# Start-up of the first block: order of constant loads, gate projection, normalisation, u split and stores, and group 1's z projection from unnormalised input

A Trainium2 kernel in Tile, reviewed for correctness before it was run.

## The reference

~~~python
import math
import jax, jax.numpy as jnp
from jax import lax
import numpy as np
D_MODEL = 1024
BATCH = 1
SEQ = 2048
DEPTH = 1
N_META = 16
D_SSD = D_MODEL
SSD_HEAD_DIM = 64
SSD_HEADS = D_SSD // SSD_HEAD_DIM
SSD_GROUPS = 4
SSD_STATE = 128
SSD_CONV_K = 4
SSD_CHUNK = 128
SSD_CONV_DIM = D_SSD + 2 * SSD_GROUPS * SSD_STATE
GLA_HEADS = 4
GLA_DK = D_MODEL // 2
GLA_DV = D_MODEL
GLA_HEAD_K = GLA_DK // GLA_HEADS
GLA_HEAD_V = GLA_DV // GLA_HEADS
GLA_GATE_RANK = 16
GLA_GATE_TEMP = 16.0
GLA_CHUNK = 64
N_BRANCH = 2
D_BRANCH = D_MODEL
IN_WIDTHS = (
    D_SSD,
    SSD_CONV_DIM,
    SSD_HEADS,
    GLA_DK,
    GLA_DK,
    GLA_DV,
    GLA_DV,
    GLA_GATE_RANK,
    N_BRANCH * D_MODEL,
)
N_IN = sum(IN_WIDTHS)
EPS = 1e-6
kernel_name = "hybrid_ssd_gla_gated_merge"
def rmsnorm(x, w):
    xf = x.astype(jnp.float32)
    y = xf * lax.rsqrt(jnp.mean(xf * xf, axis=-1, keepdims=True) + EPS)
    return (y * w).astype(x.dtype)
def split_cols(t, widths):
    out, start = [], 0
    for w in widths:
        out.append(t[..., start:start + w])
        start += w
    return out
def causal_depthwise_conv(x, w, b):
    k = w.shape[0]
    out = lax.conv_general_dilated(
        x, w[:, None, :].astype(x.dtype), window_strides=(1,), padding=[(k - 1, 0)],
        dimension_numbers=('NWC', 'WIO', 'NWC'), feature_group_count=x.shape[-1])
    return out + b
def ssd_chunked(x, dt, a, bmat, cmat, chunk, state0):
    b, l, h, p = x.shape
    n = bmat.shape[-1]
    nc = l // chunk
    xc = x.reshape(b, nc, chunk, h, p)
    bc = bmat.reshape(b, nc, chunk, h, n)
    cc = cmat.reshape(b, nc, chunk, h, n)
    dtc = dt.reshape(b, nc, chunk, h)
    da = (dt * a.astype(jnp.float32)).reshape(b, nc, chunk, h).transpose(0, 3, 1, 2)
    da_cum = jnp.cumsum(da, axis=-1)
    causal = jnp.tril(jnp.ones((chunk, chunk), dtype=bool))
    seg = da_cum[..., :, None] - da_cum[..., None, :]
    decay = jnp.exp(jnp.where(causal, seg, -jnp.inf))
    scores = jnp.einsum('bzthn,bzshn->bhzts', cc, bc)
    y_diag = jnp.einsum('bhzts,bzsh,bzshp->bzthp', scores * decay, dtc, xc)
    decay_to_end = jnp.exp(da_cum[..., -1:] - da_cum)
    states = jnp.einsum('bzshn,bhzs,bzsh,bzshp->bzhpn', bc, decay_to_end, dtc, xc)
    chunk_decay = jnp.exp(da_cum[..., -1])
    def step(s, inp):
        st, dec = inp
        return dec[..., None, None] * s + st, s
    final, prev = lax.scan(step, state0,
                           (states.transpose(1, 0, 2, 3, 4), chunk_decay.transpose(2, 0, 1)))
    prev = prev.transpose(1, 0, 2, 3, 4)
    y_off = jnp.einsum('bzthn,bzhpn,bhzt->bzthp', cc, prev, jnp.exp(da_cum))
    return (y_diag + y_off).reshape(b, l, h, p), final
def gla_chunked(q, k, v, log_a, chunk, state0):
    b, l, h, dk = q.shape
    nc = l // chunk
    def to_chunks(t):
        return t.reshape(b, nc, chunk, h, t.shape[-1]).transpose(1, 0, 3, 2, 4)
    qc, kc, vc = to_chunks(q), to_chunks(k), to_chunks(v)
    gc = jnp.cumsum(to_chunks(log_a).astype(jnp.float32), axis=3)
    causal = jnp.tril(jnp.ones((chunk, chunk), dtype=bool))[:, :, None]
    def step(s, inp):
        qi, ki, vi, gi = inp
        o_inter = jnp.einsum('bhtk,bhkv->bhtv', qi * jnp.exp(gi), s)
        rel = gi[:, :, :, None, :] - gi[:, :, None, :, :]
        rel = jnp.exp(jnp.where(causal, rel, -jnp.inf))
        att = jnp.einsum('bhtk,bhsk,bhtsk->bhts', qi, ki, rel)
        o_intra = jnp.einsum('bhts,bhsv->bhtv', att, vi)
        g_last = gi[:, :, -1]
        k_dec = ki * jnp.exp(g_last[:, :, None, :] - gi)
        s_new = jnp.exp(g_last)[..., None] * s + jnp.einsum('bhsk,bhsv->bhkv', k_dec, vi)
        return s_new, o_inter + o_intra
    final, o = lax.scan(step, state0, (qc, kc, vc, gc))
    return o.transpose(1, 0, 3, 2, 4).reshape(b, l, h, vc.shape[-1]), final
def hybrid_layer(hres, norm_w, w_in, conv_w, conv_b, dt_bias, a_log, d_skip, ssd_norm_w,
                 gla_gate_w2, gla_gate_b, gla_norm_w, w_branch, w_out):
    b, l, _ = hres.shape
    m = N_META
    u = rmsnorm(hres, norm_w)
    proj = jnp.einsum('bld,dn->bln', u, w_in)
    z, xbc, dt_raw, q, k, v, g_gla, a_lr, merge_g = split_cols(proj, IN_WIDTHS)
    xbc = jax.nn.silu(causal_depthwise_conv(xbc, conv_w, conv_b))
    xs, bm, cm = split_cols(xbc, (D_SSD, SSD_GROUPS * SSD_STATE, SSD_GROUPS * SSD_STATE))
    xs = xs.reshape(b, l, SSD_HEADS, SSD_HEAD_DIM)
    rep = SSD_HEADS // SSD_GROUPS
    bm = jnp.repeat(bm.reshape(b, l, SSD_GROUPS, SSD_STATE), rep, axis=2)
    cm = jnp.repeat(cm.reshape(b, l, SSD_GROUPS, SSD_STATE), rep, axis=2)
    dt = jax.nn.softplus((dt_raw + dt_bias).astype(jnp.float32))
    a = -jnp.exp(a_log.astype(jnp.float32))
    s0 = jnp.zeros((b, SSD_HEADS, SSD_HEAD_DIM, SSD_STATE), jnp.float32)
    y_m, s_m = ssd_chunked(xs[:, :m], dt[:, :m], a, bm[:, :m], cm[:, :m], N_META, s0)
    y_r, _ = ssd_chunked(xs[:, m:], dt[:, m:], a, bm[:, m:], cm[:, m:], SSD_CHUNK, s_m)
    y = jnp.concatenate([y_m, y_r], axis=1) + d_skip[:, None] * xs
    y = y.reshape(b, l, D_SSD) * jax.nn.silu(z)
    y_ssd = rmsnorm(y.reshape(b, l, SSD_GROUPS, D_SSD // SSD_GROUPS),
                    ssd_norm_w.reshape(SSD_GROUPS, -1)).reshape(b, l, D_SSD)
    q = q.reshape(b, l, GLA_HEADS, GLA_HEAD_K) * (GLA_HEAD_K ** -0.5)
    k = k.reshape(b, l, GLA_HEADS, GLA_HEAD_K)
    v = v.reshape(b, l, GLA_HEADS, GLA_HEAD_V)
    gate_logit = jnp.einsum('blr,rk->blk', a_lr, gla_gate_w2) + gla_gate_b
    log_a = (jax.nn.log_sigmoid(gate_logit.astype(jnp.float32)) / GLA_GATE_TEMP)
    log_a = log_a.reshape(b, l, GLA_HEADS, GLA_HEAD_K)
    st0 = jnp.zeros((b, GLA_HEADS, GLA_HEAD_K, GLA_HEAD_V), jnp.float32)
    o_m, st_m = gla_chunked(q[:, :m], k[:, :m], v[:, :m], log_a[:, :m], N_META, st0)
    o_r, _ = gla_chunked(q[:, m:], k[:, m:], v[:, m:], log_a[:, m:], GLA_CHUNK, st_m)
    o = rmsnorm(jnp.concatenate([o_m, o_r], axis=1), gla_norm_w)
    y_gla = o.reshape(b, l, GLA_DV) * jax.nn.silu(g_gla)
    branches = jnp.stack([y_ssd.astype(y_gla.dtype), y_gla], axis=2)
    branch_proj = jnp.einsum('blnc,ncd->blnd', branches, w_branch)
    gates = jax.nn.sigmoid(merge_g.reshape(b, l, N_BRANCH, D_MODEL))
    merged = jnp.sum(gates * branch_proj, axis=2)
    return hres + jnp.einsum('bld,de->ble', merged, w_out)
def setup_inputs(seed: int = 0) -> dict:
    key = jax.random.key(seed)
    ks = jax.random.split(key, 16)
    f32 = jnp.float32
    nrm = jax.random.normal
    x = nrm(ks[0], (BATCH, SEQ, D_MODEL), f32)
    meta_tokens = nrm(ks[1], (N_META, D_MODEL), f32)
    norm_w = 1.0 + 0.02 * nrm(ks[2], (DEPTH, D_MODEL), f32)
    w_in = nrm(ks[3], (DEPTH, D_MODEL, N_IN), f32) * D_MODEL ** -0.5
    conv_w = nrm(ks[4], (DEPTH, SSD_CONV_K, SSD_CONV_DIM), f32) * SSD_CONV_K ** -0.5
    conv_b = 0.02 * nrm(ks[5], (DEPTH, SSD_CONV_DIM), f32)
    dt_init = jnp.exp(jax.random.uniform(ks[6], (DEPTH, SSD_HEADS), f32,
                                         minval=math.log(1e-3), maxval=math.log(1e-1)))
    dt_bias = dt_init + jnp.log(-jnp.expm1(-dt_init))
    a_log = jnp.log(jax.random.uniform(ks[7], (DEPTH, SSD_HEADS), f32, minval=1.0, maxval=16.0))
    d_skip = 1.0 + 0.1 * nrm(ks[8], (DEPTH, SSD_HEADS), f32)
    ssd_norm_w = 1.0 + 0.02 * nrm(ks[9], (DEPTH, D_SSD), f32)
    gla_gate_w2 = nrm(ks[10], (DEPTH, GLA_GATE_RANK, GLA_DK), f32) * GLA_GATE_RANK ** -0.5
    gla_gate_b = 0.5 * nrm(ks[11], (DEPTH, GLA_DK), f32)
    gla_norm_w = 1.0 + 0.02 * nrm(ks[12], (DEPTH, GLA_HEAD_V), f32)
    w_branch = nrm(ks[13], (DEPTH, N_BRANCH, D_BRANCH, D_MODEL), f32) * D_BRANCH ** -0.5
    w_out = nrm(ks[14], (DEPTH, D_MODEL, D_MODEL), f32) * D_MODEL ** -0.5
    final_norm_w = 1.0 + 0.02 * nrm(ks[15], (D_MODEL,), f32)
    return {"x": x, "meta_tokens": meta_tokens, "norm_w": norm_w, "w_in": w_in,
            "conv_w": conv_w, "conv_b": conv_b, "dt_bias": dt_bias, "a_log": a_log,
            "d_skip": d_skip, "ssd_norm_w": ssd_norm_w, "gla_gate_w2": gla_gate_w2,
            "gla_gate_b": gla_gate_b, "gla_norm_w": gla_norm_w, "w_branch": w_branch,
            "w_out": w_out, "final_norm_w": final_norm_w}
def reference(x, meta_tokens, norm_w, w_in, conv_w, conv_b, dt_bias, a_log, d_skip, ssd_norm_w,
              gla_gate_w2, gla_gate_b, gla_norm_w, w_branch, w_out, final_norm_w):
    b = x.shape[0]
    meta = jnp.broadcast_to(meta_tokens.astype(x.dtype)[None], (b, N_META, D_MODEL))
    h = jnp.concatenate([meta, x], axis=1)
    for i in range(DEPTH):
        h = hybrid_layer(h, norm_w[i], w_in[i], conv_w[i], conv_b[i], dt_bias[i], a_log[i],
                         d_skip[i], ssd_norm_w[i], gla_gate_w2[i], gla_gate_b[i], gla_norm_w[i],
                         w_branch[i], w_out[i])
    return rmsnorm(h, final_norm_w)[:, N_META:]
_drawn_inputs = setup_inputs
def setup_inputs(seed=0):
    import zlib
    import numpy as np
    out = dict(_drawn_inputs(seed))
    spreads = {}
    factors = {'norm_w': 3.013,
     'conv_b': 19.448,
     'ssd_norm_w': 200.0,
     'gla_norm_w': 106.192,
     'final_norm_w': 23.433,
     'd_skip': 62.073}
    for name, (base, spread) in spreads.items():
        noise = np.random.default_rng([zlib.crc32(name.encode()), seed]).standard_normal(out[name].shape)
        drawn = base * np.exp(spread * noise) if base else spread * noise
        out[name] = __import__('jax').numpy.asarray(drawn.astype(out[name].dtype))
    for name, factor in factors.items():
        out[name] = (out[name] * factor).astype(out[name].dtype)
    return out
~~~

## The kernel before

This version passed the check below.

Parts that the change does not touch are left out, as marked.

~~~python
from contextlib import ExitStack, nullcontext
import concourse.bass as bass
import concourse.tile as tile
from concourse import mybir
from concourse._compat import with_exitstack
F32 = mybir.dt.float32
F32R = mybir.dt.float32r
BF16 = mybir.dt.bfloat16
U8 = mybir.dt.uint8
AF = mybir.ActivationFunctionType
ALU = mybir.AluOpType
P = 128
D = 1024
KT = 8
META = 16
BLK = 512
NCH = BLK // P
SG = 4
GH = 4
NH = 16
EPS = 1e-6
NWR = 4
NSQ = 5
NT4 = 5
NACT = 8
NC1 = 6
SPINS = 14
LEVELS = (64, 32, 16, 8, 4, 2)
NMSK = len(LEVELS) + 1
QSCALE = 128.0 ** -0.5
ITEMP = 1.0 / 16.0
T_SSD = 0
T_GLA = 16
T_GATE = 32
@with_exitstack
def trunk_kernel(ctx: ExitStack, tc: tile.TileContext, xm, xmt, w_feat, w_tok, w_zm, w_br, w_o,
                 cf32, cmsk, pvec, fnw, hvec, gw2, out):
    nc = tc.nc
    seq = xm.shape[0] - META
    nblk = seq // BLK
    cnt = [0]
    def mk(pool, shape, dt, tag, bufs=None, **kw):
        cnt[0] += 1
        if bufs is not None:
            kw["bufs"] = bufs
        return pool.tile(shape, dt, tag=tag, name=f"{tag}_{cnt[0]}", **kw)
    base = ctx.enter_context(tc.tile_pool(name="base", bufs=1))
    wdram = ctx.enter_context(tc.tile_pool(name="wdram", bufs=1, space=bass.MemoryType.DRAM))
    dpool = ctx.enter_context(tc.tile_pool(name="dpool", bufs=2, space=bass.MemoryType.DRAM))
    mhalf = base.tile([P, 4], F32, name="mhalf")
    cst = base.tile([P, 4, P], F32, name="cst")
    hgw = base.tile([P, 2], F32, name="hgw")
    end_ot = base.tile([P, NCH, 256], F32, name="end_ot")
    end_gs = [base.tile([P, BLK], F32, name=f"end_g{j}") for j in range(2)]
    nc.vector.memset(mhalf, -0.5)
    def left(name):
        return wdram.tile([P, BLK], F32, tag=name, name=name, bufs=1)
    u_left = [[left(f"u_{b}_{kt}") for kt in range(KT)] for b in range(nblk)]
    y_left = [[[left(f"y{n}_{b}_{kt}") for kt in range(KT)] for b in range(nblk)] for n in range(2)]
    HB = BLK // 2
    UNIT = 2 * BLK
    nsb = seq // UNIT
    def make_sums(pool, tag, nb, braw, sums, j, c, store):
        cs = slice(c * HB, (c + 1) * HB)
        pair = [mk(pool, [P, 512], F32, tag, bufs=nb).rearrange("p (i c) -> p i c", i=2) for _ in range(2)]
        for r, (k, t) in zip((t[:, i] for t in pair for i in range(2)), ((0, 1), (0, 0), (1, 1), (1, 0))):
            nc.sync.dma_start(r, braw(4 * k + j, t)[:, cs])
        yield
        (b12, b11), (b22, b21) = [(t[:, 0], t[:, 1]) for t in pair]
        for o, x, y in ((b11, b12, b11), (b12, b22, b12), (b22, b22, b11), (b21, b21, b22)):
            (nc.vector if store is None else nc.gpsimd).tensor_tensor(o, x, y, op=ALU.subtract)
        if store is None:
            for dst, src in zip(sums, pair):
                late_store(dst[j][:, :, cs], src, 2)
            return
        yield
        yield
        for dst, src in zip(sums, pair):
            store.dma_start(dst[j][:, :, cs], src)
    stores, step_no = {}, [0]
    def late_store(dst, src, lag=1):
        stores.setdefault(step_no[0] + lag, []).append((dst, src))
    def new_sums(name):
        return [[wdram.tile([P, 2, BLK], F32, tag=f"{name}_t{i}_{j}", name=f"{name}_t{i}_{j}", bufs=1)
                 for j in range(4)] for i in range(2)]
    def braw_u(s):
        return lambda k, t: u_left[2 * s + t][k]
    def braw_y(n, s):
        return lambda k, t: y_left[n][2 * s + t][k]
# ... lines 90 to 104 left out
    outer = ctx.enter_context(tc.tile_pool(name="outer", bufs=1))
    first = ExitStack()
    early = first.enter_context(tc.tile_pool(name="early", bufs=2))
    upools = [outer, first.enter_context(tc.tile_pool(name="upool1", bufs=1))]
    wpool = first.enter_context(tc.tile_pool(name="wpool", bufs=3))
    bpool = first.enter_context(tc.tile_pool(name="bpool", bufs=1))
    wk = first.enter_context(tc.tile_pool(name="wk", bufs=2))
    sm = first.enter_context(tc.tile_pool(name="sm", bufs=4))
    const = first.enter_context(tc.tile_pool(name="const", bufs=1))
    pj = first.enter_context(tc.tile_pool(name="pj", bufs=3, space=bass.MemoryType.PSUM))
    pt = first.enter_context(tc.tile_pool(name="pt", bufs=3, space=bass.MemoryType.PSUM))
    pc = first.enter_context(tc.tile_pool(name="pc", bufs=2, space=bass.MemoryType.PSUM))
    def bank(pool, tag):
        return mk(pool, [P, 512], F32, tag)
    ident = cst[:, 0, :]
    tri = cst[:, 1, :]
    tris = cst[:, 2:4, :]
    pv = const.tile([P, 118], F32, name="pv")
    norm_w = pv[:, 0:8]
# ... lines 124 to 129 left out
    ones_r = const.tile([P, P], F32R, name="ones_r")
    ones = ones_r.bitcast(F32)
    ones_t = mk(wk, [P, P], F32, "bt")
    nc.vector.memset(ones_t, 1.0)
    nc.scalar.activation(ones_r, ones_t, AF.Copy)
    spin_bank = mk(pc, [P, 512], F32, "pc")
    def spin(n):
        for _ in range(n):
            nc.tensor.matmul(spin_bank[:, :P], ones_t, ones_t, start=True, stop=True)
    s_ssd = const.tile([P, SG, 256], F32, name="s_ssd")
    s_gla = const.tile([P, GH, 256], F32, name="s_gla")
    tails = const.tile([P, 16, 3], F32, name="tails")
    nc.vector.memset(tails, 0.0)
    kept, unsaved, early_w = {}, [], {}
    def load_w(key, src, low=None, staging=None):
        if key in early_w:
            return early_w.pop(key)
        n = src.shape[-1]
        raw = None if key in kept else mk(*staging or (early, [P, 512], F32, "wr", NWR))[:, :n]
        hl = mk(wpool, [P, 2, 512], F32R, "whl", bufs=4)[:, :, :n]
        if raw is None:
            nc.sync.dma_start(hl.bitcast(F32), kept[key])
        else:
            if low is None:
                save(2)
            nc.sync.dma_start(raw, src)
            if u_stores and len(kept) > 2:
                nc.sync.dma_start(*u_stores.pop(0))
            def parts(eng=nc.gpsimd):
                nc.scalar.activation(hl[:, 0], raw, AF.Copy)
                eng.tensor_tensor(hl[:, 1], raw, hl[:, 0].bitcast(F32), op=ALU.subtract)
                unsaved.append((kept[key], hl.bitcast(F32)))
            kept[key] = wdram.tile([P, 2, n], F32, tag="k_" + key, name="k_" + key, bufs=1)
            if low is None:
                parts()
            else:
                low.append(parts)
        return hl[:, 0], hl[:, 1]
    def save(n):
        while len(unsaved) > n:
            nc.sync.dma_start(*unsaved.pop(0))
    def accum(ps, stat, mov, first, last, **kw):
        (sh, sl), (mh, ml) = stat, mov
        nc.tensor.matmul(ps, sh, mh, start=first, stop=False, **kw)
        nc.tensor.matmul(ps, sh, ml, start=False, stop=False, **kw)
        nc.tensor.matmul(ps, sl, mh, start=False, stop=last, **kw)
    def proj_feat(key, src, segs, moving, halves=range(2), pss=None):
        pss = pss or [bank(pj, "pj") for _ in segs]
        for half in halves:
            h, lo = load_w(f"{key}_{half}", src[:, half * 512:(half + 1) * 512])
            for k4 in range(4):
                kt = half * 4 + k4
                cs = slice(k4 * P, (k4 + 1) * P)
                for ps, (a, n) in zip(pss, segs):
                    accum(ps[:, :n], (h[:, cs], lo[:, cs]), moving(kt, a, n), kt == 0, kt == KT - 1)
        return pss
    def proj_tok(key, src, u, starts, banks, width=256, per=2, both=None):
        nq = KT // per
        opened = set()
        for q0 in range(0, nq, 2):
            if q0 == nq // 2:
                yield
            ws = [load_w(f"{key}_{q}", src[:, q * per * width:(q + 1) * per * width]) for q in (q0, q0 + 1)]
            for i, ((bk, ps), a) in enumerate(zip(banks, starts)):
                for k2 in range(2 * per):
                    kt = q0 * per + k2
                    h, lo = ws[k2 // per]
                    cs = slice(k2 % per * width, (k2 % per + 1) * width)
                    if both is not None and i >= NCH:
                        for part in (h, lo):
                            nc.tensor.matmul(ps[:2 * META], both[:, kt], part[:, cs], start=kt == 0 and part is h,
                                             stop=kt == KT - 1 and part is lo)
                        continue
                    accum(ps[:, :width], tuple(t[:, kt, a:a + P] for t in u),
                          (h[:, cs], lo[:, cs]), bk not in opened, kt == KT - 1, skip_group_check=True)
                    opened.add(bk)
    def halves_of(pool, tag):
        bks = [bank(pool, tag) for _ in range(2)]
        return bks, [(i // 2, bks[i // 2][:, i % 2 * 256:(i % 2 + 1) * 256]) for i in range(4)]
    def rstd_of(ssq, n, scale):
# ... lines 210 to 212 left out
        return r
    def split(h, lo, src):
        nc.scalar.activation(h, src, AF.Copy)
        nc.vector.tensor_tensor(lo, src, h.bitcast(F32), op=ALU.subtract)
    u_stores = []
    u_pools_taken = []
    def u_pair(tt):
        pair = mk(upools[len(u_pools_taken) % 2], [P, 2, KT * (META + BLK)], F32R, "u")[:, :, :KT * tt]
        u_pools_taken.append(tt)
        return [pair[:, i].rearrange("p (k t) -> p k t", k=KT) for i in range(2)]
    def scale_u(kt, xk, rbc):
        nc.vector.scalar_tensor_tensor(xk, xk, norm_w[:, kt:kt + 1], rbc, op0=ALU.mult, op1=ALU.mult)
    def to_u(b, kt, xk, uh, ul):
        m0 = 0 if b else META
        nc.scalar.activation(uh[:, kt, :m0 + BLK], xk, AF.Copy)
        if b:
            nc.scalar.dma_start(u_left[b][kt], xk[:, m0:])
        else:
            u_stores.append((u_left[b][kt], xk[:, m0:]))
        nc.vector.tensor_tensor(ul[:, kt, :m0 + BLK], xk, uh[:, kt, :m0 + BLK].bitcast(F32), op=ALU.subtract)
    msk = const.tile([P, NMSK, P], U8, name="msk")
    hv = const.tile([P, 2, NH], F32, name="hv")
    hcw = const.tile([P, 16, 4], F32, name="hcw")
    hcb = const.tile([P, 16], F32, name="hcb")
    hsw = const.tile([P, 8], F32, name="hsw")
    nega = const.tile([P, NH], F32, name="nega")
    w2 = const.tile([48, 512], F32R, name="w2")
    def const_loads():
        nc.sync.dma_start(hv, hvec)
        w2r = mk(early, [P, META + BLK], F32, "acc", bufs=4)[:48, :512]
        for i in range(3):
            nc.sync.dma_start(w2r[16 * i:16 * i + 16, :], gw2)
        nc.sync.dma_start(cst[:, 2:], cf32[:, 2:])
        mstg = mk(wk, [P, D], F32, "tok4", bufs=NT4)[:, :NMSK * P]
        nc.sync.dma_start(mstg, cmsk)
        return w2r, mstg
    def first_consts(w2r, mstg):
        nc.vector.tensor_scalar(hcw, conv_w, 0.5, None, op0=ALU.mult)
        nc.vector.tensor_scalar(hcb, conv_b, 0.5, None, op0=ALU.mult)
# ... lines 252 to 254 left out
        nc.vector.tensor_scalar(nega, nega, -1.0, None, op0=ALU.mult)
        nc.scalar.activation(w2, w2r, AF.Copy)
        nc.vector.tensor_tensor(w2[32:48], w2r[32:48], w2[32:48].bitcast(F32), op=ALU.subtract)
        nc.vector.tensor_copy(msk.rearrange("p l t -> p (l t)"), mstg)
    def first_u():
        tt = META + BLK
        uh, ul = u_pair(tt)
        pair = mk(upools[1], [P, 2, KT * (META + BLK)], F32R, "u")
        xh, xl = [pair[:, i].rearrange("p (k t) -> p k t", k=KT) for i in range(2)]
        xs = [mk(wk, [P, META + BLK], F32, "act", bufs=NACT) for _ in range(KT)]
        zw, parts = {}, []
        def fetch_x(kt):
            (nc.scalar if kt in (1, 3) else nc.sync).dma_start(xs[kt], xmt[:, kt, :tt])
        def fetch_w(kt):
            zw[kt] = load_w(f"zm_{kt}", w_zm[:, kt * 288:(kt + 1) * 288], parts, kt > 3 and (wk, [P, BLK], F32, "sq", NSQ))
        nc.scalar.dma_start(pv, pvec)
        for kt in range(KT):
            fetch_x(kt)
            if kt < 4:
                fetch_w(kt)
        sq = [mk(wk, [P, 2, META + BLK], F32, "tok4", bufs=NT4) for _ in range(KT // 2)]
        total = [sq[0][:, 0], sq[2][:, 0]]
        def part_x(kt):
            nc.scalar.activation(xh[:, kt], xs[kt], AF.Identity, scale=norm_w[:, kt:kt + 1])
            nc.vector.scalar_tensor_tensor(xl[:, kt], xs[kt], norm_w[:, kt:kt + 1], xh[:, kt].bitcast(F32),
                                           op0=ALU.mult, op1=ALU.subtract)
        def square(kt, eng):
            dst = sq[kt // 2][:, kt % 2]
            if eng is nc.scalar:
                eng.activation(dst, xs[kt], AF.Square)
            else:
                eng.tensor_tensor(dst, xs[kt], xs[kt], op=ALU.mult)
        def add_square(kt):
            t = total[kt // 4]
            nc.vector.tensor_tensor(t, t, sq[kt // 2][:, kt % 2], op=ALU.add)
        banks = [bank(*pl) for pl in [(pj, "pj")] * 3 + [(pc, "pc")] * 2]
        at = [META + c * P for c in range(NCH)] + [0]
        n = len(at)
        def zm(kt, rows=range(n)):
            h, lo = zw[kt]
            for i in rows:
                c0 = 256 if i == NCH else 0
                accum(banks[i][:, c0:288], tuple(t[:, kt, at[i]:at[i] + P] for t in (xh, xl)),
                      (h[:, c0:288], lo[:, c0:288]), kt == 0, kt == KT - 1)
        ps = bank(pt, "pt")
        def tokens(j):
            for i, a in enumerate(at):
                nc.tensor.matmul(ps[:, 2 * i:2 * i + 2], total[j][:, a:a + P], ones[:, :2],
                                 start=j == 0 and i == 0, stop=j == 1, skip_group_check=True)
        spin(SPINS)
        V, S, G = nc.vector, nc.scalar, nc.gpsimd
        for kt in range(4):
            part_x(kt)
            parts[kt](V)
            if kt:
                square(kt - 1, S)
            if kt > 1:
                add_square(kt - 1)
            zm(kt)
        for kt in range(4, KT):
            fetch_w(kt)
        save(0)
        for kt in range(4, KT):
            square(kt - 1, S)
            part_x(kt)
            parts[kt](V)
            if kt != 5:
                add_square(kt - 1)
            if kt < 6:
                zm(kt)
            if kt == 4:
                tokens(0)
        square(KT - 1, S)
        add_square(KT - 1)
        tokens(1)
        low = []
        for key in ("s0_0", "s0_1", "s1_0", "s1_1"):
            t0, half = int(key[1]), int(key[3])
            early_w[key] = load_w(key, w_feat[T_SSD + t0][:, half * 512:(half + 1) * 512], low)
        nc.sync.dma_start(cst[:, :2], cf32[:, :2])
        staged = const_loads()
        save(0)
        r = mk(sm, [P, n], F32, "rs5", bufs=1)
        nc.vector.tensor_scalar(r, ps[:, :2 * n].rearrange("p (i two) -> p i two", two=2)[:, :, 0], 1.0 / D, EPS,
                                op0=ALU.mult, op1=ALU.add)
        nc.gpsimd.tensor_tensor(r, r, mhalf[:, 0:1].to_broadcast([P, n]), op=ALU.pow)
        low[0](G)
        low[1](G)
        first_consts(*staged)
        zm(6)
        rb, rm = bank(pt, "pt"), bank(pt, "pt")
        for c in range(NCH):
            nc.tensor.matmul(rb[:, c * P:(c + 1) * P], r[:, c:c + 1].to_broadcast([P, P]), ident,
                             start=True, stop=True)
        nc.tensor.matmul(rm[:, :META], r[:META, NCH:].to_broadcast([META, P]), ident[:META, :META],
                         start=True, stop=True)
        zm(7)
        rbc = s_gla.rearrange("p h c -> p (h c)")[:, :tt]
        nc.scalar.activation(rbc[:, META:], rb, AF.Copy)
        nc.scalar.activation(rbc[:, :META], rm[:, :META], AF.Copy)
        zt = [mk(wk, [P, 3, 288], F32, "tok4", bufs=NT4) for _ in range(2)]
        zr = [zt[i // 3][:, i % 3] for i in range(n)]
        for i in range(n):
            c0 = 256 if i == NCH else 0
            nc.scalar.activation(zr[i][:, c0:], banks[i][:, c0:288], AF.Identity, scale=r[:, i:i + 1])
        def scale(kt):
            scale_u(kt, xs[kt], rbc)
        def parts_u(kt):
            to_u(0, kt, xs[kt], uh, ul)
        def moving(kt, a, n):
            return tuple(t[:, kt, a:a + n] for t in (xh, xl))
        return (uh, ul), zr, moving, rbc, scale, parts_u, low[2:]
    def load_u(b):
        row0 = META + b * BLK
        uh, ul = u_pair(BLK)
        def fetch(src):
            xt = mk(early, [P, META + BLK], F32, "acc", bufs=4)[:, :BLK]
            nc.sync.dma_start(xt, src)
            return xt
        def fetch_rows(c):
            r0 = row0 + c * P
            return [fetch(xm[r0:r0 + P, i * BLK:(i + 1) * BLK]) for i in range(2)]
        def rows_rstd(xts, n):
            ss = mk(sm, [P, 1], F32, "ss")
            s2 = mk(sm, [P, 2], F32, "ss2")
            for i, xt in enumerate(xts):
                nc.scalar.activation(xt, xt, AF.Square, accum_out=s2[:, i:i + 1])
            nc.vector.tensor_tensor(ss, s2[:, 0:1], s2[:, 1:2], op=ALU.add)
            r = mk(sm, [P, 1], F32, "rs1")
            nc.vector.tensor_scalar(r[:n], ss[:n], 1.0 / D, EPS, op0=ALU.mult, op1=ALU.add)
            nc.gpsimd.tensor_tensor(r[:n], r[:n], mhalf[:n, 0:1], op=ALU.pow)
            return r
        rs = []
        rows = fetch_rows(0)
        yield
        for c in range(NCH):
            got, rows = rows, fetch_rows(c + 1) if c + 1 < NCH else None
            rs.append(rows_rstd(got, P))
            yield
        rb = bank(pt, "pt")
        for c in range(NCH):
            nc.tensor.matmul(rb[:, c * P:(c + 1) * P], rs[c].to_broadcast([P, P]), ident, start=True, stop=True)
        rbc = mk(early, [P, 3 + META + BLK], F32, "cin")[:, :BLK]
        nc.scalar.activation(rbc, rb, AF.Copy)
        cols = [fetch(xmt[:, kt, row0:row0 + BLK]) for kt in range(2)]
        yield
        for kt in range(KT):
            if kt + 2 < KT:
                cols.append(fetch(xmt[:, kt + 2, row0:row0 + BLK]))
            xk = cols[kt]
            scale_u(kt, xk, rbc)
            to_u(b, kt, xk, uh, ul)
            yield
        return uh, ul
    next_u = {}
    def fetch_u(b):
        next_u[b] = yield from load_u(b)
    class Block:
        pass
# ... lines 414 to 432 left out
    def dt_chain(o, psd):
# ... lines 434 to 437 left out
        def low_rank():
            for i in range(nck):
                nc.scalar.activation(
                    o.alr[:, i].rearrange("p (r c) -> p r c", c=16),
                    psd[i][:, 272:288].unsqueeze(1).to_broadcast([P, 3, 16]), AF.Copy)
        x = t80("dx")
        for i in range(nck):
# ... lines 445 to 460 left out
        nc.vector.tensor_tensor(ln, ln, e, op=ALU.subtract)
        dt = tkd[:, :nck]
        nc.vector.scalar_tensor_tensor(dt, x, 0.0, ln, op0=ALU.max, op1=ALU.add)
        nc.vector.tensor_tensor(x, dt, nega.unsqueeze(1).to_broadcast([P, nck, NH]), op=ALU.mult)
        yield
        ps = bank(pt, "pt")
# ... lines 467 to 481 left out
        if m0:
            nc.scalar.activation(ecu[:, :nck], tkc[:, :nck], AF.Exp)
            yield
        nc.vector.tensor_tensor(wde[:, :nck], wde[:, :nck], dt, op=ALU.mult)
        if not m0:
            nc.scalar.activation(ecu[:, :nck], tkc[:, :nck], AF.Exp)
# ... lines 488 to 492 left out
        if m0:
            yield
        nc.scalar.activation(cr, ps[:NH], AF.Copy)
        nc.scalar.dma_start(o.cumd, cr)
    def gates(o):
        m0, tt, chunks, g_all = o.m0, o.tt, o.chunks, o.g_all
        ast = mk(wk, [P, META + BLK], F32R, "act", bufs=NACT)[:48, :tt]
        for a, n in ([(0, META), (m0, BLK)] if m0 else [(0, BLK)]):
            ps = bank(pt, "pt")
            for i, (ca, cn) in enumerate(chunks):
                if a <= ca < a + n:
                    nc.tensor.transpose(ps[:48, ca - a:ca - a + cn], o.alr[:cn, i], ident[:cn, :cn])
            nc.scalar.activation(ast[:, a:a + n], ps[:48, :n], AF.Copy)
            nc.vector.tensor_tensor(ast[:32, a:a + n], ps[:32, :n], ast[:32, a:a + n].bitcast(F32),
                                    op=ALU.subtract)
            nc.scalar.activation(ast[:16, a:a + n], ps[:16, :n], AF.Copy)
        yield
        for h2 in range(0, GH, 2):
# ... lines 511 to 516 left out
                    nc.tensor.matmul(ps[:, :n], w2[:, h * P:(h + 1) * P], ast[:, a:a + n],
                                     start=True, stop=True)
                    nc.vector.tensor_scalar(gm[:, a:a + n], ps[:, :n], gb, 0.0, op0=ALU.add, op1=ALU.min)
                    nc.scalar.activation(g_all[:, h, a:a + n], ps[:, :n], AF.Abs, bias=gb)
            ga = g_all[:, h2:h2 + 2, :tt]
            nc.scalar.activation(ga, ga, AF.Exp, scale=-1.0)
            nc.scalar.activation(ga, ga, AF.Ln, bias=1.0)
            yield
            for h in (h2, h2 + 1):
                nc.vector.tensor_tensor(gmt[:, h % 2, :tt], gmt[:, h % 2, :tt], g_all[:, h, :tt], op=ALU.subtract)
                for a, n in chunks:
                    nc.vector.tensor_tensor_scan(g_all[:, h, a:a + n], ones[:, :n], gmt[:, h % 2, a:a + n], 0.0,
                                                 op0=ALU.mult, op1=ALU.add)
                yield
    def ssd_proj(o, g):
        m0, tt = o.m0, o.tt
        feats = []
        zs = mk(wk, [P, NCH, 256], F32, "tok4", bufs=NT4)
        if g == 0:
            pss = [bank(*pl) for pl in [(pj, "pj")] * 3 + [(pt, "pt")]]
            yield from proj_tok("zm", w_zm, o.u, o.starts, list(enumerate(pss)), 288, 1)
            begin(dt_chain(o, pss))
            done = [(ps[:, :256], zs[:, c]) for c, ps in enumerate(pss[:NCH])]
        else:
            if m0 and g == 1:
                o.both = mk(early, [P, KT, 2 * META], F32R, "both", bufs=1)
                nc.scalar.activation(o.both[:, :, :META], o.u[0][:, :, :META].bitcast(F32), AF.Copy)
                nc.vector.tensor_copy(o.both[:, :, META:], o.u[1][:, :, :META].bitcast(F32))
            pss, places = halves_of(pj, "pj")
            yield from proj_tok(f"z{g}", w_tok[g], o.u, o.starts, places)
            done = [(ps, zs[:, 2 * r:2 * r + 2].rearrange("p c f -> p (c f)")) for r, ps in enumerate(pss)]
        for ps, dst in done:
            nc.scalar.activation(dst, ps, AF.Tanh, scale=0.5)
            nc.vector.scalar_tensor_tensor(dst, dst, 1.0, ps, op0=ALU.add, op1=ALU.mult)
        yield
        for j in range(4):
            ti = g * 4 + j
            pss = proj_feat(f"s{ti}", w_feat[T_SSD + ti], o.segs_all, o.mov)
            cin = mk(early, [P, 3 + META + BLK], F32, "cin")
            acc = mk(early, [P, META + BLK], F32, "acc", bufs=4)[:, :tt]
            nc.scalar.activation(cin[:, 0:3], tails[:, ti, :], AF.Copy)
            for ps, (a, n) in zip(pss, o.segs_all):
                nc.scalar.activation(cin[:, 3 + a:3 + a + n], ps[:, :n], AF.Copy)
                nc.scalar.activation(acc[:, a:a + n], ps[:, :n], AF.Identity, scale=hcw[:, ti, 3:4],
                                     bias=hcb[:, ti:ti + 1])
            nc.gpsimd.tensor_copy(tails[:, ti, :], cin[:, tt:tt + 3])
            for k in range(3):
                nc.vector.scalar_tensor_tensor(acc, cin[:, k:k + tt], hcw[:, ti, k:k + 1], acc,
                                               op0=ALU.mult, op1=ALU.add)
            f = mk(wk, [P, META + BLK], F32, "act", bufs=NACT)
            nc.scalar.activation(f[:, :tt], acc, AF.Tanh)
            nc.vector.scalar_tensor_tensor(f[:, :tt], f[:, :tt], 1.0, acc, op0=ALU.add, op1=ALU.mult)
            feats.append(f)
            yield
        begin(ssd_scan(o, g, feats, zs))
    def first_group():
        u, zr, moving, rbc, scale, parts_u, low = first_u()
        o = new_block(0, u)
        tt = o.tt
        zs = mk(wk, [P, NCH, 256], F32, "tok4", bufs=NT4)
        dt = dt_chain(o, zr[NCH:] + zr[:NCH])
        cins, accs, feats = {}, {}, {}
        ready = []
        def fetch_s(j):
            for half in range(2):
                key = f"s{j}_{half}"
                early_w[key] = load_w(key, w_feat[T_SSD + j][:, half * 512:(half + 1) * 512], ready)
        def split_w():
            while ready:
                ready.pop(0)()
        def product(j, between=lambda: None):
            pss = None
            for half in range(2):
                pss = proj_feat(f"s{j}", w_feat[T_SSD + j], o.segs_all, moving, [half], pss)
                if half == 0:
                    between()
            return pss
        def evict(j, pss):
            cins[j] = cin = mk(early, [P, 3 + META + BLK], F32, "cin")
            accs[j] = acc = mk(early, [P, META + BLK], F32, "acc", bufs=4)[:, :tt]
            nc.scalar.activation(cin[:, 0:3], tails[:, j, :], AF.Copy)
            for ps, (a, n) in zip(pss, o.segs_all):
                nc.vector.tensor_tensor(cin[:, 3 + a:3 + a + n], ps[:, :n], rbc[:, a:a + n], op=ALU.mult)
            nc.scalar.activation(acc, cin[:, 3:3 + tt], AF.Identity, scale=hcw[:, j, 3:4], bias=hcb[:, j:j + 1])
            nc.gpsimd.tensor_copy(tails[:, j, :], cin[:, tt:tt + 3])
        def taps(j):
            for k in range(3):
                nc.vector.scalar_tensor_tensor(accs[j], cins[j][:, k:k + tt], hcw[:, j, k:k + 1], accs[j],
                                               op0=ALU.mult, op1=ALU.add)
        def squash(j):
            feats[j] = f = mk(wk, [P, META + BLK], F32, "act", bufs=NACT)
            nc.scalar.activation(f[:, :tt], accs[j], AF.Tanh)
        def gated(j):
            nc.vector.scalar_tensor_tensor(feats[j][:, :tt], feats[j][:, :tt], 1.0, accs[j],
                                           op0=ALU.add, op1=ALU.mult)
        def store_u(n):
            for _ in range(min(n, len(u_stores))):
                nc.sync.dma_start(*u_stores.pop(0))
        scale(0)
        scale(1)
        next(dt)
        scale(2)
        scale(3)
        p0 = product(0)
        for part in low:
            part()
        next(dt)
        parts_u(0)
        parts_u(1)
        fetch_s(2)
        store_u(2)
        save(0)
        evict(0, p0)
        split_w()
        next(dt)
        p1 = product(1, lambda: next(dt))
        fetch_s(3)
        save(0)
        taps(0)
        squash(0)
        next(dt)
        parts_u(2)
        parts_u(3)
        store_u(2)
        evict(1, p1)
        split_w()
        gated(0)
        p2 = product(2, lambda: next(dt))
        for q in range(2):
            early_w[f"z1_{q}"] = load_w(f"z1_{q}", w_tok[1][:, q * 512:(q + 1) * 512], ready)
        save(0)
        taps(1)
        scale(4)
        scale(5)
        squash(1)
        next(dt, None)
        parts_u(4)
        evict(2, p2)
        split_w()
        gated(1)
        p3 = product(3)
        parts_u(5)
        store_u(2)
        taps(2)
        squash(2)
        scale(6)
        scale(7)
        for c in range(NCH):
            nc.scalar.activation(zs[:, c], zr[c][:, :256], AF.Tanh, scale=0.5)
        parts_u(6)
        evict(3, p3)
        parts_u(7)
        store_u(2)
        gated(2)
        taps(3)
        squash(3)
        gated(3)
        for c in range(NCH):
            nc.vector.scalar_tensor_tensor(zs[:, c], zs[:, c], 1.0, zr[c][:, :256], op0=ALU.add, op1=ALU.mult)
        begin(ssd_scan(o, 0, [feats[j] for j in range(4)], zs))
        return o
    cbs = {}
    def fetch_cb(o, g, c):
        cbs[g, c] = cb = mk(early, [P, 4, P], F32, "cb", bufs=3)
        nc.scalar.dma_start(cb, o.cumd[4 * g:4 * g + 4, c * P:(c + 1) * P].unsqueeze(0).to_broadcast([P, 4, P]))
    def ssd_scan(o, g, feats, zs):
        m0, ci0 = o.m0, o.ci0
        tkd, tkc, wde, ecu, dec = o.tkd, o.tkc, o.wde, o.ecu, o.dec
        x0, x1, bf, cf = feats
        fetch_cb(o, g, 0)
        fetch_cb(o, g, 1)
        yield
        hs = slice(4 * g, 4 * g + 4)
        def hb(t, n):
            return t.unsqueeze(2).to_broadcast([n, 4, 64])
        if m0:
            ps = bank(pt, "pt")
            for j, f in enumerate((x0, x1, bf)):
                nc.tensor.transpose(ps[:META, j * P:(j + 1) * P], f[:, :META], ident)
            xw = mk(wk, [P, 4, 64], F32, "c1", bufs=NC1)
            nc.vector.tensor_tensor(xw[:META], ps[:META, :256].rearrange("p (a c) -> p a c", c=64),
                                    hb(wde[:META, 0, hs], META), op=ALU.mult)
            btm = mk(wk, [P, P], F32, "bt")
            nc.scalar.activation(btm[:META], ps[:META, 256:384], AF.Copy)
        def meta_state():
            ps = bank(pc, "pc")
# ... lines 703 to 706 left out
        for c in range(NCH):
            a = m0 + c * P
            nc.tensor.matmul(sc[:, c * P:(c + 1) * P], bf[:, a:a + P], cf[:, a:a + P], start=True, stop=True)
        scm = mk(wk, [P, NCH, P], F32, "sq", bufs=NSQ)
        nc.vector.tensor_tensor(scm, sc.rearrange("p (c t) -> p c t", t=P),
                                tri.unsqueeze(1).to_broadcast([P, NCH, P]), op=ALU.mult)
# ... lines 713 to 715 left out
        def before(c):
# ... lines 717 to 731 left out
            bt = mk(wk, [P, P], F32, "bt")
            nc.scalar.activation(bt, ps[:, 256:384], AF.Copy)
            dm = mk(wk, [P, 4, P], F32, "sq", bufs=NSQ)
            for h in range(4):
                nc.vector.tensor_scalar(dm[:, h], cb[:, h], o.ntc[:, ci, 4 * g + h:4 * g + h + 1], 0.0,
# ... lines 737 to 740 left out
        def after(c):
# ... lines 742 to 759 left out
            nc.vector.tensor_tensor(yof, yof, yt[:, c], op=ALU.add)
            nc.vector.tensor_tensor(yt[:, c], yof, zs[:, c], op=ALU.mult)
            jk = mk(wk, [P, 256], BF16, "junk", bufs=1)
            nc.scalar.activation(jk, yt[:, c], AF.Square, accum_out=ssq[:, c:c + 1])
# ... lines 764 to 775 left out
        for c in range(NCH):
            nc.scalar.activation(yt[:, c], yt[:, c], AF.Identity, scale=r[:, c:c + 1])
        yield
        for j in range(2):
# ... lines 780 to 782 left out
            yo = mk(wk, [P, BLK], F32, "gg", bufs=4)
            nc.scalar.activation(yo, ps, AF.Identity, scale=hsw[:, 2 * g + j:2 * g + j + 1])
            nc.scalar.dma_start(y_left[0][o.b][2 * g + j], yo)
    def gla_keys(o, h):
        t0 = T_GLA + 4 * h
        qs = mk(wk, [P, META + BLK], F32, "act", bufs=NACT)
        ps, = proj_feat(f"g{t0}", w_feat[t0], o.segs_real, o.mov)
        nc.scalar.activation(qs[:, :BLK], ps, AF.Copy, scale=QSCALE)
        yield
        kf = mk(wk, [P, META + BLK], F32, "act", bufs=NACT)
        for ps, (a, n) in zip(proj_feat(f"g{t0 + 1}", w_feat[t0 + 1], o.segs_all, o.mov), o.segs_all):
            nc.scalar.activation(kf[:, a:a + n], ps[:, :n], AF.Copy)
        return qs, kf
    def gla_values(o, h):
# ... lines 797 to 799 left out
        vm = None
        pss, places = halves_of(pj, "pj")
        if m0:
            vm = mk(wk, [P, 256], F32, "c1", bufs=NC1)[:2 * META]
            pv5 = bank(pt, "pt")
            places.append((2, pv5[:, :256]))
        yield from proj_tok(f"v{h}", w_tok[SG + h], o.u, o.starts + [0] * o.ci0, places, both=o.both)
        if m0:
            nc.scalar.activation(vm, pv5[:2 * META, :256], AF.Copy)
        for r, ps in enumerate(pss):
            split(*[t[:, 2 * r:2 * r + 2].rearrange("p c f -> p (c f)") for t in (vh, vl)], ps)
        return (vh, vl), vm
    def gla_gates(o, h, gs):
        t0 = T_GLA + 4 * h
        end = o.b == nblk - 1 and h == GH - 1
        for j in range(2):
            pss = None
# ... lines 817 to 1085 left out
    def pool2(name, bufs, **kw):
        return second.enter_context(tc.tile_pool(name=name, bufs=bufs, reuse_waits="tile", **kw))
# ... lines 1088 to 1101 left out
    m_left = [[wdram.tile([P, 4, BLK], F32, tag=f"m_{b}_{j}", name=f"m_{b}_{j}", bufs=1) for j in range(2)]
              for b in range(nblk)]
    USES = {2: (0, 0), 5: (1, 1), 4: (1, 0), 3: (0, 1)}
# ... lines 1105 to 1113 left out
    class Stage:
# ... lines 1115 to 1131 left out
        def load_a(self, n):
            def raw(i, j):
                return raw_a(self.araw(n, i, j))
            if n not in self.a:
# ... lines 1136 to 1259 left out
    PS = (1, 2, 6, 7, 5, 3, 4)
# ... lines 1261 to 1265 left out
    AHEAD, LOAD = 5, 7.5
# ... lines 1267 to 1371 left out
def kernel(**inputs):
# ... lines 1373 to 1377 left out
    for name, a in _layout(inputs).items():
        a = _np.ascontiguousarray(a)
        arrays[f"in_{name}"] = a
        args.append(nc.dram_tensor(f"in_{name}", a.shape, mybir.dt.from_np(a.dtype), kind="ExternalInput").ap())
    shape = inputs["x"].shape
    args.append(nc.dram_tensor("out_h", shape[1:], F32, kind="ExternalOutput").ap())
# ... lines 1384 to 1388 left out
~~~

## The change

The change shortens the critical path at the start of the first block. Constants are fetched earlier, one more gate-projection step runs before the row statistics are ready, and fewer warm-up matmuls are issued. Group 1's z projection uses the already split `x * norm_w` and multiplies by the row rstd afterwards. The split of the normalised `u` can then be spread later across the first group's convolution work, and `both` is built one group later.

~~~diff
--- before.py
+++ after.py
@@ -23,9 +23,9 @@
 NSQ = 5
 NT4 = 5
 NACT = 8
 NC1 = 6
-SPINS = 14
+SPINS = 11
 LEVELS = (64, 32, 16, 8, 4, 2)
 NMSK = len(LEVELS) + 1
 QSCALE = 128.0 ** -0.5
 ITEMP = 1.0 / 16.0
@@ -313,58 +313,60 @@
             zm(kt)
         for kt in range(4, KT):
             fetch_w(kt)
         save(0)
+        nc.sync.dma_start(cst[:, :2], cf32[:, :2])
+        staged = const_loads()
         for kt in range(4, KT):
             square(kt - 1, S)
             part_x(kt)
             parts[kt](V)
             if kt != 5:
                 add_square(kt - 1)
-            if kt < 6:
+            if kt < 7:
                 zm(kt)
             if kt == 4:
                 tokens(0)
+            if kt == 5:
+                save(0)
         square(KT - 1, S)
         add_square(KT - 1)
         tokens(1)
+        first_consts(*staged)
         low = []
         for key in ("s0_0", "s0_1", "s1_0", "s1_1"):
             t0, half = int(key[1]), int(key[3])
             early_w[key] = load_w(key, w_feat[T_SSD + t0][:, half * 512:(half + 1) * 512], low)
-        nc.sync.dma_start(cst[:, :2], cf32[:, :2])
-        staged = const_loads()
         save(0)
         r = mk(sm, [P, n], F32, "rs5", bufs=1)
         nc.vector.tensor_scalar(r, ps[:, :2 * n].rearrange("p (i two) -> p i two", two=2)[:, :, 0], 1.0 / D, EPS,
                                 op0=ALU.mult, op1=ALU.add)
         nc.gpsimd.tensor_tensor(r, r, mhalf[:, 0:1].to_broadcast([P, n]), op=ALU.pow)
         low[0](G)
         low[1](G)
-        first_consts(*staged)
-        zm(6)
+        zm(7)
         rb, rm = bank(pt, "pt"), bank(pt, "pt")
         for c in range(NCH):
             nc.tensor.matmul(rb[:, c * P:(c + 1) * P], r[:, c:c + 1].to_broadcast([P, P]), ident,
                              start=True, stop=True)
         nc.tensor.matmul(rm[:, :META], r[:META, NCH:].to_broadcast([META, P]), ident[:META, :META],
                          start=True, stop=True)
-        zm(7)
-        rbc = s_gla.rearrange("p h c -> p (h c)")[:, :tt]
-        nc.scalar.activation(rbc[:, META:], rb, AF.Copy)
-        nc.scalar.activation(rbc[:, :META], rm[:, :META], AF.Copy)
         zt = [mk(wk, [P, 3, 288], F32, "tok4", bufs=NT4) for _ in range(2)]
         zr = [zt[i // 3][:, i % 3] for i in range(n)]
         for i in range(n):
             c0 = 256 if i == NCH else 0
             nc.scalar.activation(zr[i][:, c0:], banks[i][:, c0:288], AF.Identity, scale=r[:, i:i + 1])
+        rbc = s_gla.rearrange("p h c -> p (h c)")[:, :tt]
+        nc.scalar.activation(rbc[:, META:], rb, AF.Copy)
+        nc.scalar.activation(rbc[:, :META], rm[:, :META], AF.Copy)
         def scale(kt):
             scale_u(kt, xs[kt], rbc)
+            u_stores.append((u_left[0][kt], xs[kt][:, META:]))
         def parts_u(kt):
-            to_u(0, kt, xs[kt], uh, ul)
+            split(uh[:, kt], ul[:, kt], xs[kt])
         def moving(kt, a, n):
             return tuple(t[:, kt, a:a + n] for t in (xh, xl))
-        return (uh, ul), zr, moving, rbc, scale, parts_u, low[2:]
+        return (uh, ul), (xh, xl), r, zr, moving, rbc, scale, parts_u, low[2:]
     def load_u(b):
         row0 = META + b * BLK
         uh, ul = u_pair(BLK)
         def fetch(src):
@@ -537,14 +539,20 @@
             yield from proj_tok("zm", w_zm, o.u, o.starts, list(enumerate(pss)), 288, 1)
             begin(dt_chain(o, pss))
             done = [(ps[:, :256], zs[:, c]) for c, ps in enumerate(pss[:NCH])]
         else:
-            if m0 and g == 1:
+            if m0 and g == 2:
                 o.both = mk(early, [P, KT, 2 * META], F32R, "both", bufs=1)
                 nc.scalar.activation(o.both[:, :, :META], o.u[0][:, :, :META].bitcast(F32), AF.Copy)
                 nc.vector.tensor_copy(o.both[:, :, META:], o.u[1][:, :, :META].bitcast(F32))
+            raw = m0 and g == 1
             pss, places = halves_of(pj, "pj")
-            yield from proj_tok(f"z{g}", w_tok[g], o.u, o.starts, places)
+            yield from proj_tok(f"z{g}", w_tok[g], o.raw if raw else o.u, o.starts, places)
+            if raw:
+                banks, pss = pss, [mk(wk, [P, BLK], F32, "sq", bufs=NSQ) for _ in range(2)]
+                for c in range(NCH):
+                    cs = slice(c % 2 * 256, (c % 2 + 1) * 256)
+                    nc.scalar.activation(pss[c // 2][:, cs], banks[c // 2][:, cs], AF.Identity, scale=o.r[:, c:c + 1])
             done = [(ps, zs[:, 2 * r:2 * r + 2].rearrange("p c f -> p (c f)")) for r, ps in enumerate(pss)]
         for ps, dst in done:
             nc.scalar.activation(dst, ps, AF.Tanh, scale=0.5)
             nc.vector.scalar_tensor_tensor(dst, dst, 1.0, ps, op0=ALU.add, op1=ALU.mult)
@@ -569,10 +577,11 @@
             feats.append(f)
             yield
         begin(ssd_scan(o, g, feats, zs))
     def first_group():
-        u, zr, moving, rbc, scale, parts_u, low = first_u()
+        u, raw, r, zr, moving, rbc, scale, parts_u, low = first_u()
         o = new_block(0, u)
+        o.raw, o.r = raw, r
         tt = o.tt
         zs = mk(wk, [P, NCH, 256], F32, "tok4", bufs=NT4)
         dt = dt_chain(o, zr[NCH:] + zr[:NCH])
         cins, accs, feats = {}, {}, {}
@@ -611,67 +620,66 @@
                                            op0=ALU.add, op1=ALU.mult)
         def store_u(n):
             for _ in range(min(n, len(u_stores))):
                 nc.sync.dma_start(*u_stores.pop(0))
+        next(dt)
         scale(0)
         scale(1)
-        next(dt)
-        scale(2)
-        scale(3)
         p0 = product(0)
         for part in low:
             part()
         next(dt)
-        parts_u(0)
-        parts_u(1)
+        scale(2)
         fetch_s(2)
-        store_u(2)
+        store_u(3)
         save(0)
         evict(0, p0)
         split_w()
         next(dt)
         p1 = product(1, lambda: next(dt))
         fetch_s(3)
         save(0)
         taps(0)
+        parts_u(0)
         squash(0)
         next(dt)
-        parts_u(2)
-        parts_u(3)
-        store_u(2)
         evict(1, p1)
         split_w()
         gated(0)
         p2 = product(2, lambda: next(dt))
         for q in range(2):
             early_w[f"z1_{q}"] = load_w(f"z1_{q}", w_tok[1][:, q * 512:(q + 1) * 512], ready)
         save(0)
         taps(1)
-        scale(4)
-        scale(5)
+        parts_u(1)
         squash(1)
         next(dt, None)
-        parts_u(4)
         evict(2, p2)
         split_w()
         gated(1)
         p3 = product(3)
-        parts_u(5)
-        store_u(2)
+        scale(3)
+        store_u(1)
+        parts_u(2)
         taps(2)
         squash(2)
+        evict(3, p3)
+        for c in range(NCH):
+            nc.scalar.activation(zs[:, c], zr[c][:, :256], AF.Tanh, scale=0.5)
+        gated(2)
+        parts_u(3)
+        taps(3)
+        scale(4)
+        scale(5)
+        squash(3)
+        parts_u(4)
+        parts_u(5)
+        gated(3)
         scale(6)
         scale(7)
-        for c in range(NCH):
-            nc.scalar.activation(zs[:, c], zr[c][:, :256], AF.Tanh, scale=0.5)
         parts_u(6)
-        evict(3, p3)
         parts_u(7)
-        store_u(2)
-        gated(2)
-        taps(3)
-        squash(3)
-        gated(3)
+        store_u(4)
         for c in range(NCH):
             nc.vector.scalar_tensor_tensor(zs[:, c], zs[:, c], 1.0, zr[c][:, :256], op0=ALU.add, op1=ALU.mult)
         begin(ssd_scan(o, 0, [feats[j] for j in range(4)], zs))
         return o
~~~

## The check

The check is the build for the chip, then a run in the instruction-level simulator with its race detector on. The run must end, and the outputs must be finite and agree with the reference within bounds. The ways it can end:

A. it passes
B. a data race: two accesses to the same memory (SBUF, PSUM or DRAM) that nothing orders, a PSUM bank conflict among them
C. a semaphore race: a wait that different increments can meet, or an increment or clear that is not ordered with a wait and can change what the wait sees
D. deadlock or hang: instructions wait on each other for ever, whether the build finds the cycle, the simulator stops, or the run times out
E. NaN or inf turns up in an output or on the way
F. wrong values: finite, but they differ from the reference by more than the check allows
G. a read of memory that was never written or still holds another tile's data, or an access out of bounds
H. the build refuses the kernel: no space, an operand or instruction that the hardware rules do not allow, or a check of the builder such as low-precision accumulation
I. the chip stops the program with an error

## The review, before the run

**`act` slots (8).** The eight `xs` tiles fill the tag, so each `squash(j)` needs a dead `xs` tile.
- Each dies after its `parts_u` and its store. Stores are now queued in `scale`.
- `fetch_s(2)` makes two `load_w` calls, and each pops one store (u0, u1). `store_u(3)` then finds only u2.
- `store_u(1)` takes u3 and `store_u(4)` takes u4 to u7, which makes eight pushed and eight popped.
- `parts_u(0)` to `parts_u(3)` precede `squash(0)` to `squash(3)` respectively, and the matching store is issued before each. A slot is therefore always obtainable.
- Every `parts_u(k)` follows `scale(k)`, so no unscaled data is split or stored.

**`whl` slots (4).** `zw[4]` to `zw[7]` occupy all four.
- Release needs both the `zm` matmuls and the save DMA. `zm(4)`, `zm(5)` and `zm(6)` now run in the loop.
- The new `save(0)` at `kt == 5` stores 4 and 5, and the later `save(0)` stores 6 and 7.
- `low[0]` and `low[1]` need two slots and can take those of 4 and 5. `low[2:]` runs after `zm(7)`. `zm(6)` follows `parts[6](V)` and `part_x(6)`.

**`tok4` (5).** Four `sq` tiles plus the earlier `mstg` make exactly five. `zt` is written after `tokens(1)` and `first_consts`, which release them. `w2r` holds one of four `acc` slots and dies in `first_consts`, before `evict(0)`.

**`cin` (2), `pj` (3).** `evict(3)` moves up but still follows `taps(1)`, which frees `cins[1]`. Each product takes two banks and follows the eviction of the one before. `p3` follows `evict(2)`.

**`rbc` in `s_gla`.** It is written before any `scale` or `evict`, and its last read is `scale(7)` inside `first_group`. The GLA state uses it later in code order, so the dependency is tracked.

**`dt` generator.** There are still seven advances, the last with a default. Moving the first above `scale(0)` is harmless because it reads `zr`, which is already written.

**Group 1's z.** `xh` and `xl` have the shape and offsets of `uh` and `ul`, and `part_x` writes them fully.
- `at` and `r` put chunk c in column c. `halves_of` puts chunk c in bank `c // 2`, columns `c % 2 * 256`, and the new slice matches.
- Multiplying by rstd after the product is exact algebra, as the other first-group features already do. The three-term split keeps the precision.
- For later blocks `m0` is 0, so the branch is off.

**`xh`/`xl` lifetime.** Block 1's `u_pair` shares the `upool1` slot. Its first write comes only after `load_u` has yielded for four row groups and the column fetch. The z1 matmuls sit on either side of a single yield, and the first z1 weights are prefetched in `first_group`, so that projection comes next. Even a late read would only delay the slot, as long as it stands before that write in code order.

**`sq` slots (5).** Two new tiles are written and fully read with no yield between them. The only scan running is group 0's, in its first steps, holding at most `scm` and a chunk or two of `dm`. That is five at worst.

**`rs5`.** It has one buffer, and `r` now lives until z1. The visible code has no other user, and `rstd_of` is partly left out.

**PSUM.** z1's banks are read by ScalarE only after the group closes. `tokens` and `rb`/`rm` keep their start flags and three `pt` banks.

**Least trust.** `o.both` moves from `g == 1` to `g == 2`. `gla_values` reads `both=o.both`, so a GLA head scheduled between groups 1 and 2 would find it missing. The driver is left out. However, `T_SSD` tiles precede `T_GLA`, so all groups probably run before the heads.

A 89%, B 1%, C 0.5%, D 4%, E 0.5%, F 2%, G 1%, H 2%, I 0%.

Forecast: A

## The result

The version passed the check. It also gave the right result on a Trainium2 chip.

## An earlier try

An earlier version of this change deadlocked:

~~~text
DeadlockException: Deadlock detected!
Tile act_84_769 (needed by I-770, InstActivation from kernel.py::617) is waiting for a slot of tag 'act' of pool 'wk' (bufs=8); all of that tag's slots are held by act_10_280, act_11_281, act_12_282, act_5_275, act_6_276, act_7_277, act_8_278, act_9_279.
Tile pj_88_793 (needed by I-797, InstMatmult from kernel.py::173) is waiting for a slot of tag 'pj' of pool 'pj' (bufs=3); all of that tag's slots are held by pj_76_701, pj_77_702, pj_87_792.
Tile wr_112_1051 (needed by I-1053, InstDMACopy from kernel.py::155) is waiting for a slot of tag 'wr' of pool 'early' (bufs=4); all of that tag's slots are held by wr_80_756, wr_82_760, wr_91_849, wr_93_853.
If the tiles on a line above must be live at the same time, raise bufs= for their tag or give some of them another tag.
  line 1392, in kernel: with tile.TileContext(nc, schedule_with_timeline_sim=True) as tc:
~~~

From that version to this one:

~~~diff
--- before.py
+++ after.py
@@ -633,41 +633,41 @@
         store_u(3)
         save(0)
         evict(0, p0)
         split_w()
         next(dt)
         p1 = product(1, lambda: next(dt))
         fetch_s(3)
         save(0)
         taps(0)
+        parts_u(0)
         squash(0)
-        parts_u(0)
         next(dt)
         evict(1, p1)
         split_w()
         gated(0)
         p2 = product(2, lambda: next(dt))
         for q in range(2):
             early_w[f"z1_{q}"] = load_w(f"z1_{q}", w_tok[1][:, q * 512:(q + 1) * 512], ready)
         save(0)
         taps(1)
+        parts_u(1)
         squash(1)
         next(dt, None)
-        parts_u(1)
         evict(2, p2)
         split_w()
         gated(1)
         p3 = product(3)
         scale(3)
         store_u(1)
+        parts_u(2)
         taps(2)
         squash(2)
-        parts_u(2)
         evict(3, p3)
         for c in range(NCH):
             nc.scalar.activation(zs[:, c], zr[c][:, :256], AF.Tanh, scale=0.5)
         gated(2)
         parts_u(3)
         taps(3)
         scale(4)
         scale(5)
         squash(3)
~~~

## Which parts matter

Each of these was run through the same check:

- the change without its part at lines 334 to 354 (from `nc.sync.dma_start(cst[:, :2], cf32[:, :2])`) of the kernel before: gave wrong values ("output 0 (1, 2048, 1024): relative error 1.253e-01 (under 2e-2 is asked for); farthest at (0, 220, 573): -7.829900741577148 for 32.63376235961914")

## Why

**The `act` slots.** The tag has eight slots (`NACT = 8`), and `first_u` fills them with the eight `xs` tiles, `act_5` to `act_12`. Each `squash(j)` opens one more tile, so one more `xs` tile must be released first. Its last accessors are the store queued in `scale` and the `split` in `parts_u`.

The earlier try had `squash(0)` before `parts_u(0)`, and it deadlocked.
- The holders were the `xs` tiles, written first in code order.
- The waiter was `act_84`. The `mk` counter places it: `fetch_s(3)` makes two `wr` and two `whl` tiles, `wr_80` to 83, and the next is the tile of `squash(0)`. `cin` and `acc` of `evict(1)` then account for 85 and 86, and `pj_87` and `pj_88` are the banks of `product(2)`.
- The reader that would free `xs[0]` was the `split` in `parts_u(0)`, which came after the waiter. The split's first instruction is on ScalarE, as is the waiting `Tanh`, and the scheduler did not bring it ahead.

The other two lines follow from this. `pj_76` and `pj_77` are the banks of `p1`, released by `evict(1)`, which stands after `squash(0)`. The `wr` tiles wait for `split_w`, which stands later still.

The final version puts `parts_u(0)`, `parts_u(1)` and `parts_u(2)` before their `squash`; `parts_u(3)` already stood there. By reading, moving only the first would leave `squash(1)` waiting for `xs[1]` in the same way; not run.

**The stores.** They too must run before the `squash` that reuses the tile can start. The two `load_w` calls of `fetch_s(2)` pop u0 and u1, and `store_u(3)` takes u2. `store_u(1)` takes u3 before `squash(3)`, and `store_u(4)` takes the rest. A store issued after its `squash` in code order would hold the slot until the scheduler ran it; not run.

**The gate projection.** Each `kt` must enter the sums exactly once: 0 to 3 in the first loop, 4 to 6 through `if kt < 7:`, and 7 in the single `zm(7)` after it. The run without the part at old lines 334 to 354 restores the old `zm(6)` there and keeps `if kt < 7:`. By count, `zm(6)` then accumulates twice, since only `kt == 0` starts the group. This corrupts z of group 0 and the step-size and low-rank gate columns. The printed error, 1.253e-01 with its worst at row 220 in the first block, fits this. The same run also keeps two copies of the constant loads, of `first_consts` and probably of the `rbc` copies. By reading, the repeats write the same values, though lines 252 to 254 are left out. That run therefore points to two edits that must move together, though it does not isolate them; it shows no weakness in the full change.

**Group 1's z.** The product reads `o.raw`, which `part_x` wrote without rstd, and the new activation applies `scale=o.r[:, c:c + 1]`. Using `o.u` with that scale would normalise twice; using `o.raw` without it would not normalise. Neither was run.

**Order of the rest.** `r` feeds the `rb` and `rm` matmuls, then `rbc`, and every `scale` comes after `first_u`. `tok4` holds four `sq` tiles and `mstg`, which is exactly five. `first_consts`, which frees `mstg`, still stands before `zt` is written.

**Not settled.** No run isolates the move of `o.both` to group 2, the longer life of `rs5`, the two extra `sq` tiles, or `SPINS`. The passing run covers them together. Nothing printed shows the time saved.

## On a chip

The chip run gave the right result, so here the simulator pass was confirmed, at least once. The Trainium skill's page on PSUM says that the written-bits persist from the previous kernel and that a mistake in accumulation flags raises no error; the code opens its sums with a start flag, as in `kt == 0`. How this version behaves on other inputs, and how long it takes on the chip, rests on nothing shown.

## The review in hindsight

The review forecast A and was right. The deciding step was its `act` count: "`parts_u(0)` to `parts_u(3)` precede `squash(0)` to `squash(3)` respectively, and the matching store is issued before each." The earlier try broke that order in three of the four places and deadlocked on that tag. The review's store tally, eight pushed and eight popped, closed the other half of the release condition.

The `zm` check was thinner. The review noted that `zm(4)`, `zm(5)` and `zm(6)` run in the loop, but it used this for slot release and did not state that all eight steps occur once. The partial run suggests that a repeat can be the difference between a pass and wrong values. This did not affect the forecast.

Its choice of `o.both` as least trusted was a fair doubt, since the driver is left out. No run isolates it.

## What to carry to other kernels

When work is delayed to shorten a critical path, list for each full tag the tiles that hold its slots and the accesses to each that are still to come. Check that, for one of these tiles, they stand before the write that needs the slot or can be scheduled ahead of it: the earlier try had a `parts_u` on the wrong side of its `squash` in three places and deadlocked. When steps of an accumulation move between loops, count every step over all places, because a repeated step can end in finite wrong values and no error. Read a run with one part taken out as a test of that mixture, since it may run moved code twice.
